# A change to a kernel

A Trainium2 kernel in Tile for eight cores. Each change is traced through the code before it is run; then its result is given, and at the end why.

## The inputs

From the reference program:

~~~python
D_MODEL = 1024
BATCH = 1
SEQ = 1024
DEPTH = 1
N_MIXERS = 2
N_LAYERS_A = (DEPTH + N_MIXERS - 1) // N_MIXERS
N_LAYERS_B = DEPTH // N_MIXERS
N_META = 16
D_RNN = D_MODEL
N_LRU_BLOCKS = 4
LRU_BLOCK = D_RNN // N_LRU_BLOCKS
CONV_WIDTH = 4
LRU_C = 8.0
HEAD_DIM = 64
N_Q_HEADS = D_MODEL // HEAD_DIM
N_KV_HEADS = 4
Q_PER_KV = N_Q_HEADS // N_KV_HEADS
WINDOW = 128
QKV_WIDTH = (N_Q_HEADS + 2 * N_KV_HEADS) * HEAD_DIM
N_BUCKETS = 32
MAX_EXACT = N_BUCKETS // 2
MAX_DISTANCE = WINDOW
N_EXPERTS = 64
TOP_K = 8
N_GROUPS = 8
TOPK_GROUPS = 4
D_EXPERT = 256
D_SHARED = 256
ROUTED_SCALE = 2.5
EXPERT_BLOCK = 256
ALPHA = (2 * DEPTH) ** 0.25
BETA = (8 * DEPTH) ** -0.25
LN_EPS = 1e-5
kernel_name = "hybrid_rglru_swa_sink_moe_deepnorm"
_drawn_inputs = setup_float32
def setup_float32(seed: int = 0) -> dict:
    key = jax.random.key(0)
    ks = jax.random.split(key, 24)
    f32 = jnp.float32
    nrm = lambda k, s, sc: jax.random.normal(k, s, f32) * sc
    u = jax.random.uniform(ks[8], (N_LAYERS_A, D_RNN), f32, minval=0.9, maxval=0.999)
    s8 = u ** (1.0 / LRU_C)
    a_param = jnp.log(s8) - jnp.log1p(-s8)
    return {
        "x": nrm(ks[0], (BATCH, SEQ, D_MODEL), 1.0),
        "meta_tokens": nrm(ks[1], (N_META, D_MODEL), 1.0),
        "rg_w_in": nrm(ks[2], (N_LAYERS_A, D_MODEL, 2 * D_RNN), D_MODEL ** -0.5),
        "rg_b_in": nrm(ks[3], (N_LAYERS_A, 2 * D_RNN), 0.01),
        "rg_conv_w": nrm(ks[4], (N_LAYERS_A, CONV_WIDTH, D_RNN), CONV_WIDTH ** -0.5),
        "rg_conv_b": nrm(ks[5], (N_LAYERS_A, D_RNN), 0.01),
        "rg_w_gates": nrm(ks[6], (N_LAYERS_A, N_LRU_BLOCKS, LRU_BLOCK, 2 * LRU_BLOCK), LRU_BLOCK ** -0.5),
        "rg_b_gates": nrm(ks[7], (N_LAYERS_A, N_LRU_BLOCKS, 2 * LRU_BLOCK), 0.01),
        "rg_a_param": a_param,
        "rg_w_out": nrm(ks[9], (N_LAYERS_A, D_RNN, D_MODEL), D_RNN ** -0.5 * BETA),
        "attn_w_qkv": nrm(ks[10], (N_LAYERS_B, D_MODEL, QKV_WIDTH), D_MODEL ** -0.5),
        "attn_sinks": nrm(ks[11], (N_LAYERS_B, N_Q_HEADS), 1.0),
        "attn_w_o": nrm(ks[12], (N_LAYERS_B, N_Q_HEADS * HEAD_DIM, D_MODEL), (N_Q_HEADS * HEAD_DIM) ** -0.5 * BETA),
        "rel_bias_table": nrm(ks[13], (N_BUCKETS, N_Q_HEADS), 0.5),
        "ln_gain": 1.0 + nrm(ks[14], (DEPTH, 2, D_MODEL), 0.02),
        "ln_bias": nrm(ks[15], (DEPTH, 2, D_MODEL), 0.02),
        "router_w": nrm(ks[16], (DEPTH, D_MODEL, N_EXPERTS), D_MODEL ** -0.5),
        "router_bias": nrm(ks[17], (DEPTH, N_EXPERTS), 0.01),
        "expert_w_gu": nrm(ks[18], (DEPTH, N_EXPERTS, D_MODEL, 2 * D_EXPERT), D_MODEL ** -0.5),
        "expert_w_down": nrm(ks[19], (DEPTH, N_EXPERTS, D_EXPERT, D_MODEL), D_EXPERT ** -0.5 * BETA),
        "shared_w_gu": nrm(ks[20], (DEPTH, D_MODEL, 2 * D_SHARED), D_MODEL ** -0.5),
        "shared_w_down": nrm(ks[21], (DEPTH, D_SHARED, D_MODEL), D_SHARED ** -0.5 * BETA),
    }
def setup_float32(seed=0):
    import zlib
    import numpy as np
    out = dict(_drawn_inputs(seed))
    spreads = {}
    factors = {'rg_b_gates': 16.76}
    for name, (base, spread) in spreads.items():
        noise = np.random.default_rng([zlib.crc32(name.encode()), seed]).standard_normal(out[name].shape)
        drawn = base * np.exp(spread * noise) if base else spread * noise
        out[name] = __import__('jax').numpy.asarray(drawn.astype(out[name].dtype))
    for name, factor in factors.items():
        out[name] = (out[name] * factor).astype(out[name].dtype)
    return out
def setup_inputs():
    return {k: jnp.asarray(v).astype(jnp.bfloat16) for k, v in setup_float32(0).items()}
~~~

## The kernel

This version passes the check below. Parts that the changes do not touch are left out, as marked.

~~~python
import concourse.bass as bass
from concourse.ap import dram_disjoint_views
from concourse import mybir
F16 = mybir.dt.float16
F32 = mybir.dt.float32
BF = mybir.dt.bfloat16
I32 = mybir.dt.int32
AF = mybir.ActivationFunctionType
OP = mybir.AluOpType
AX = mybir.AxisListType
P = 128
D = 1024
KD = 8
NC = 8
META = 16
PRE = 16
HALF = 512
L = PRE + HALF
NOIDX = 2000.0
EL = 8
FE = 256
ALPHA = 2.0 ** 0.25
EPS = 1e-5
# ... lines 24 to 29 stand in the diff
AHI = 1.1875
ALO = 2.0 ** 0.25 - AHI
GROUPS = [list(range(8))]
def input_shard_spec():
    return {
        "rg_conv_w": (None, None, ("core_a", "core_b")),
        "rg_conv_b": (None, ("core_a", "core_b")),
# ... lines 37 to 42 left out
def kernel(tc, ins, outs):
# ... lines 44 to 50 left out
    class Ordered:
# ... lines 52 to 55 left out
        def __getattr__(self, op):
            f = getattr(self.eng, op)
            def call(*a_, **k_):
                i_ = f(*a_, **k_)
# ... lines 60 to 66 left out
    PE, DV, AC, GP = Ordered(nc.tensor), Ordered(nc.vector), Ordered(nc.scalar), Ordered(nc.gpsimd)
    def bulk_dma(o, i, window=4, gate=None):
        ins_ = nc.sync.dma_start(out=o, in_=i)
        if gate is not None:
            tc.add_manual_dep(ins_.ins, gate.ins.name, SYNC, reason="bulk gate")
        bulk.append(ins_)
        if len(bulk) > window:
            tc.add_manual_dep(ins_.ins, bulk[-1 - window].ins.name, SYNC, reason="bulk window")
        return ins_
    with (
        tc.tile_pool(name="const", bufs=1) as cp,
        tc.tile_pool(name="wts", bufs=1) as wp,
        tc.tile_pool(name="dram", bufs=1, space=bass.MemoryType.DRAM) as dr,
        tc.tile_pool(name="ps", bufs=1, space=bass.MemoryType.PSUM) as pp,
    ):
        def bank(shape, tag, dt=F32):
            return pp.tile(shape, dt, name="bank_" + tag, tag=tag, bufs=BANKS[tag])
        zero = cp.tile([P, D], BF, name="zero")
        nc.vector.memset(zero[:, 0:512], 0.0)
        nc.gpsimd.memset(zero[:, 512:], 0.0)
        iota_i = cp.tile([P, CAP], I32, name="iota_i")
# ... lines 88 to 90 left out
        iota1 = cp.tile([P, CAP], F16, name="iota1")
        nc.vector.tensor_scalar(out=iota1[:], in0=iota_i[:], scalar1=1.0, scalar2=None, op0=OP.add)
        iota = cp.tile([P, CAP], F16, name="iota")
        nc.vector.tensor_copy(iota[:], iota_i[:])
        pidx = cp.tile([P, 1], F32, name="pidx")
        nc.vector.tensor_copy(pidx[:], pidx_i[:])
        ident = cp.tile([P, P], BF, name="ident")
        nc.vector.tensor_scalar(out=ident[:], in0=iota[:, 0:P], scalar1=pidx[:, 0:1], scalar2=None, op0=OP.is_equal)
        flag = cp.tile([P, 2], F32, name="flag")
        nc.vector.tensor_copy(flag[:], iota_i[:, 0:2])
        half1 = cp.tile([P, 2], F32, name="half1")
        h1all = dr.tile([1024, D], BF, name="h1all")
        acc = dr.tile([1024, D], BF, name="acc")
        hown = cp.tile([P, D], BF, name="hown")
        h1b = cp.tile([P, D], BF, name="h1b")
        lnp = cp.tile([P, 4, D], BF, name="lnp")
# ... lines 107 to 117 stand in the diff
        onesb = cp.tile([P, P], BF, name="onesb")
        nc.gpsimd.memset(onesb[:], 1.0)
        identA = cp.tile([P, P], BF, name="identA")
        nc.gpsimd.tensor_scalar(out=identA[:], in0=ident[:], scalar1=AHI, scalar2=None, op0=OP.mult)
        identB = cp.tile([P, P], BF, name="identB")
        nc.gpsimd.tensor_scalar(out=identB[:], in0=ident[:], scalar1=ALO, scalar2=None, op0=OP.mult)
        rwf = cp.tile([P, KD, 64], F32, name="rwf")
        G = cp.tile([P, KD, 64], F32, name="G")
        SC = cp.tile([P, 2, 64], F32, name="SC")
        onesf = cp.tile([P, P], F32, name="onesf")
        nc.gpsimd.memset(onesf[:], 1.0)
        prow = cp.tile([16, P], BF, name="prow")
        prowb = cp.tile([4, P], BF, name="prowb")
        prow2 = cp.tile([16, P], BF, name="prow2")
        prm = cp.tile([P, 36], F32, name="prm")
# ... lines 133 to 141 stand in the diff
            nc.sync.dma_start(out=xm[PRE:, :], in_=x[HALF - PRE:HALF, :])
            nc.sync.dma_start(out=xm[0:PRE, :], in_=ins["meta_tokens"][:, :])
            for j in range(2):
                nc.scalar.dma_start(out=prow[4 * j:4 + 4 * j, :], in_=ins["rg_conv_w"][0, :, j * P:(j + 1) * P])
            nc.scalar.dma_start(out=prow[8:10, :], in_=rows2(ins["rg_conv_b"][0]))
            nc.scalar.dma_start(out=prow[10:14, :], in_=rows2(ins["rg_b_gates"][0, 0]))
            nc.scalar.dma_start(out=prow[14:16, :], in_=rows2(ins["rg_a_param"][0]))
            pid = nc.sync.partition_id()
            pida = nc.scalar.partition_id()
            pidv = nc.vector.partition_id()
            pidp = nc.gpsimd.partition_id()
            blk = pid // 2
            half = pid % 2
            wv = ins["rg_w_in"][0].rearrange("(k p) f -> p k f", p=P)
            for i in range(3):
                bulk_dma(xs[:, i, :], x[bass.ds(half * HALF + i * P, P), :], **big)
            for q in range(2):
                bulk_dma(win[:, 4 * q:4 * q + 4, 0:2 * P], wv[:, 4 * q:4 * q + 4, bass.ds(blk * 256 + 1024, 256)], **big)
            bulk_dma(xs[:, 3, :], x[bass.ds(half * HALF + 3 * P, P), :], **big)
            bulk_dma(wg[:], ins["rg_w_gates"][0, 0].rearrange("(k p) f -> p k f", p=P), **big)
            bulk_dma(win[:, :, 2 * P:], wv[:, :, bass.ds(blk * 256, 256)], **big)
            bin2 = ins["rg_b_in"][0].rearrange("(t f) -> t f", t=2)
            for t in range(2):
                nc.scalar.dma_start(out=prowb[2 * t:2 * t + 2, :], in_=rows2(bin2[1 - t, bass.ds(pida // 2 * 256, 256)]))
            nc.scalar.dma_start(out=prow2[0:8, :], in_=rows2(ins["ln_gain"][0, 0]))
            nc.scalar.dma_start(out=prow2[8:16, :], in_=rows2(ins["ln_bias"][0, 0]))
            pre = [AC.preload_act_table_set("natural_log_exp_and_others")]
            bulk_dma(rw[:], ins["router_w"][0].rearrange("(k p) e -> p k e", p=P), **big)
            wov = ins["rg_w_out"][0].rearrange("(k p) f -> p k f", p=P)
            for q in range(8):
                bulk_dma(wout[:, q, :], wov[:, q, :])
            nc.scalar.dma_start(out=rb[:], in_=ins["router_bias"][0:1, :].to_broadcast([P, 64]))
# ... lines 174 to 189 stand in the diff
            diag = pa.tile([P, 2, 4, P], BF, name="diag")
            xr = pa.tile([P, 2, L + 3], BF, name="xr")
            xc = pa.tile([P, 2, L], BF, name="xc")
            sp = pa.tile([P, 24], F32, name="sp")
            e1 = pa.tile([P, CH], F32, name="e1")
            a = pa.tile([P, 2, L], F32, name="a")
            a2 = pa.tile([P, 2, L], F32, name="a2")
            bx = pa.tile([P, 2, L], F32, name="bx")
            hs = pa.tile([P, 2, L], F32, name="hs")
            ca = pa.tile([P, 2, L], BF, name="ca")
            y = pa.tile([P, 2, HALF], BF, name="y")
            pwm = bank([P, 512], "a")
# ... lines 202 to 212 left out
            pt = bank([P, KD, 2, PRE], "t", BF)
# ... lines 214 to 224 left out
            def load_tile(i):
                pt = bank([P, KD, P], "t", BF)
# ... lines 227 to 235 left out
            for i in range(3):
                pt = load_tile(i)
# ... lines 238 to 261 left out
            def gate_mm(c, j, t):
                cs = slice(*chunks[c])
                pg = bank([P, cs.stop - cs.start], "t")
# ... lines 265 to 301 left out
            pt = load_tile(3)
# ... lines 303 to 332 left out
            ccm = tc.collective(replica_groups=GROUPS, shared_outs=[zra[:], zrb[:]], sems=2)
            cc = ccm.__enter__()
# ... lines 335 to 349 left out
            hscan(0, 1)
            hscan(1, 1)
            zsf = zsb[:].bitcast(F32)
            for j in range(2):
                payload(0, 4, j, zsa, ca)
            na = cc.remote_dma_broadcast_einops(zra[:], zsa[:], remote_sem=cc.sems[0], rearrange="R p S t -> S p R t")
            DV.tensor_copy(zsf[:, :, P:], hs[:, :, L - 1].unsqueeze(1).to_broadcast([P, NC, 2]))
            for j in range(2):
                plast = payload(0, 4, j, zsb, hs)
            nb = cc.remote_dma_broadcast_einops(zrb[:].bitcast(F32), zsf, remote_sem=cc.sems[1], rearrange="R p S t -> S p R t")
            DV.tensor_copy(hown[:].unsqueeze(1), xs[:, bass.ds(pidv // 2, 1), :])
            GS = pa.tile([P, 2, 64], F32, name="GS")
            Wb = pa.tile([P, KD, 64], F32, name="Wb")
            GP.tensor_copy(rwf[:], rw[:])
            for k in range(KD):
                GP.tensor_scalar(out=G[:, k, :], in0=rwf[:, k, :], scalar1=prm[:, 20 + k:21 + k], scalar2=None, op0=OP.mult)
            GP.tensor_tensor(out=Wb[:], in0=rwf[:], in1=prm[:, 28:36].unsqueeze(2).to_broadcast([P, KD, 64]), op=OP.mult)
            po = [bank([P, 512], "g") for _ in range(2)]
            def resid(q):
                for i_, idm in enumerate((identA, identB)):
                    PE.matmul(po[q][:], idm[:], hown[:, q * 512:(q + 1) * 512], start=i_ == 0, stop=False)
            def ln_bcast(w_):
                for i_ in range(2):
                    for q in range(2):
                        row = (lrow, brow)[i_]
                        pb_ = bank([P, 512], "t")
                        PE.matmul(pb_[:], onesb[0:1, :], row[0:1, w_, q * 512:(q + 1) * 512], start=True, stop=True)
                        AC.copy(lnp[:, 2 * w_ + i_, q * 512:(q + 1) * 512], pb_[:])
            ln_bcast(0)
            warm(5)
            resid(0)
            resid(1)
            warm(2)
            cc.wait_inc(cc.sems[0], na, acquire=[zra[:]])
            cc.wait_inc(cc.sems[1], nb, acquire=[zrb[:]])
            ccm.__exit__(None, None, None)
            hin = cp.tile([P, 4, 2], F32, name="hin")
            hini = DV.tensor_scalar(out=hin[:], in0=zrb[:].bitcast(F32).rearrange("p (b h) f -> p b h f", h=2)[:, :, 0, P:], scalar1=half1[:, 0:1], scalar2=None, op0=OP.mult)
            zT = cp.tile([P, KD, P], BF, name="zT")
            za4 = zra[:].rearrange("p (b h) f -> p b h f", h=2)
            zb4 = zrb[:].rearrange("p (b h) f -> p b h f", h=2)
            for k in range(KD):
# ... lines 392 to 403 left out
            for n in range(4):
                bulk_dma(accv[:, n, :], zero[:], gate=hini)
        with tc.tile_pool(name="pm", bufs=1) as pm, tc.tile_pool(name="pw", bufs=2) as pw:
            identf = pm.tile([P, P], F32, name="identf")
            GP.tensor_copy(identf[:], ident[:])
            tri = pm.tile([P, P], F16, name="tri")
            DV.tensor_scalar(out=tri[:], in0=iota[:, 0:P], scalar1=pidx[:, 0:1], scalar2=None, op0=OP.is_gt)
            tril = pm.tile([P, P], BF, name="tril")
            DV.tensor_scalar(out=tril[:], in0=iota[:, 0:P], scalar1=pidx[:, 0:1], scalar2=None, op0=OP.is_lt)
            ones = pm.tile([P, P], F16, name="ones")
# ... lines 414 to 421 stand in the diff
            DV.tensor_scalar(out=tid[:], in0=tid[:], scalar1=pidx[:, 0:1], scalar2=None, op0=OP.add)
            DV.tensor_copy(B[:, :, :, 0], tid[:].unsqueeze(2).to_broadcast([P, NC, EL]))
            def finish_stats(st, gi):
                mv = pm.tile([P, 6], F32, name=f"mv{gi}")
                DV.bn_aggr(mv[:, 0:2], st[:].rearrange("p a b -> p (a b)"))
                DV.tensor_scalar(out=mv[:, 3:4], in0=mv[:, 1:2], scalar1=EPS, scalar2=None, op0=OP.add)
                GP.tensor_tensor(out=mv[:, 2:3], in0=mv[:, 3:4], in1=mhalf[:], op=OP.pow)
                DV.tensor_scalar(out=mv[:, 4:5], in0=mv[:, 0:1], scalar1=-1.0, scalar2=None, op0=OP.mult)
                return mv
            def apply_ln(zt, mv, gi, dst, q):
                sl = slice(q * 512, (q + 1) * 512)
                DV.scalar_tensor_tensor(out=zt[:, sl], in0=zt[:, sl], scalar=mv[:, 0:1], in1=lnp[:, gi, sl], op0=OP.subtract, op1=OP.mult)
                DV.scalar_tensor_tensor(out=dst[:, sl], in0=zt[:, sl], scalar=mv[:, 2:3], in1=lnp[:, gi + 1, sl], op0=OP.mult, op1=OP.add)
            zt = pm.tile([P, D], F32, name="zt", tag="zt")
            zTf = pm.tile([P, KD, P], F32, name="zTf", tag="zTf")
            st = pm.tile([P, 2, 6], F32, name="st0")
            lnw = wp.tile([P, D], F32, name="lnw", tag="wo")
            Wr = pm.tile([P, NC, EL], F32, name="Wr")
# ... lines 440 to 442 left out
            for q in range(2):
                sl = slice(q * 512, (q + 1) * 512)
# ... lines 445 to 448 left out
            for q in range(2):
                ptf[q] = bank([P, 4, P], "t")
                for k in range(4):
                    PE.transpose(ptf[q][:, k, :], zt[:, (4 * q + k) * P:(4 * q + k + 1) * P], identf[:])
                AC.copy(zTf[:, 4 * q:4 * q + 4, :], ptf[q][:])
            for k in range(KD):
                PE.matmul(pl[:], zTf[:, k, :], G[:, k, :], start=k == 0, stop=k == KD - 1)
            mv = pm.tile([P, 6], F32, name="mv0")
            DV.bn_aggr(mv[:, 0:2], st[:].rearrange("p a b -> p (a b)"))
            DV.tensor_scalar(out=mv[:, 3:4], in0=mv[:, 1:2], scalar1=EPS, scalar2=None, op0=OP.add)
            GP.tensor_tensor(out=mv[:, 2:3], in0=mv[:, 3:4], in1=mhalf[:], op=OP.pow)
            DV.tensor_scalar(out=mv[:, 4:5], in0=mv[:, 0:1], scalar1=-1.0, scalar2=None, op0=OP.mult)
            ccm = tc.collective(replica_groups=GROUPS, shared_outs=[*h1views, Wr[:]], sems=3)
            cc = ccm.__enter__()
            nh = []
            sl = [slice(0, 512), slice(512, D)]
            def ln_a(q):
                DV.scalar_tensor_tensor(out=lnw[:, sl[q]], in0=zt[:, sl[q]], scalar=mv[:, 0:1], in1=lnp[:, 0, sl[q]], op0=OP.subtract, op1=OP.mult)
            def ln_b(q):
                DV.scalar_tensor_tensor(out=h1b[:, sl[q]], in0=lnw[:, sl[q]], scalar=mv[:, 2:3], in1=lnp[:, 1, sl[q]], op0=OP.mult, op1=OP.add)
            def send_h1(q):
                nh.append(cc.remote_dma_broadcast_einops(h1v[q][:, :, sl[q]], h1b[:, sl[q]], remote_sem=cc.sems[q], repeat="R p d -> S p R d"))
            ln_a(0)
            ln_b(0)
            send_h1(0)
            ln_a(1)
            lg = pm.tile([P, 2, 64], F32, name="lg")
            DV.scalar_tensor_tensor(out=lg[:, 0, :], in0=SC[:, 0, :], scalar=mv[:, 4:5], in1=pl[:], op0=OP.mult, op1=OP.add)
            DV.scalar_tensor_tensor(out=lg[:, 1, :], in0=lg[:, 0, :], scalar=mv[:, 2:3], in1=SC[:, 1, :], op0=OP.mult, op1=OP.add)
            sc = pm.tile([P, 64], F32, name="sc")
            AC.activation(sc[:], lg[:, 1, :], AF.Tanh, scale=0.5)
            ln_b(1)
            DV.tensor_scalar(out=sc[:], in0=sc[:], scalar1=0.5, scalar2=0.5, op0=OP.mult, op1=OP.add)
# ... lines 482 to 503 left out
            W = pm.tile([P, 64], F32, name="W")
            wlast = DV.tensor_scalar(out=W[:], in0=ws[:], scalar1=wsum[:, 1:2], scalar2=2.5, op0=OP.mult, op1=OP.mult)
# ... lines 506 to 508 left out
            nw = cc.remote_dma_broadcast_einops(Wr[:], W[:].rearrange("p (s e) -> p s e", s=NC), remote_sem=cc.sems[2], rearrange="R p S e -> S p R e")
            send_h1(1)
            cc.wait_inc(cc.sems[0], nh[0], acquire=[h1views[0]])
            cc.wait_inc(cc.sems[1], nh[1], acquire=[h1views[1]])
            cc.wait_inc(cc.sems[2], nw, acquire=[Wr[:]])
            ccm.__exit__(None, None, None)
            def shared_expert():
                pth = bank([P, KD, P], "t", BF)
                for k in range(KD):
                    PE.transpose(pth[:, k, :], h1b[:, k * P:(k + 1) * P], ident[:])
                h1T = pm.tile([P, KD, P], BF, name="h1T")
                AC.copy(h1T[:], pth[:])
                psg = bank([P, 512], "g")
                for k in range(KD):
                    PE.matmul(psg[:], h1T[:, k, :], sgu[:, k, :], start=k == 0, stop=k == KD - 1)
                ssl = pm.tile([P, FE], F32, name="ssl")
                AC.activation(ssl[:], psg[:, 0:FE], AF.Silu)
                sact = pm.tile([P, FE], BF, name="sact")
                DV.tensor_tensor(out=sact[:], in0=psg[:, FE:], in1=ssl[:], op=OP.mult)
                psT = bank([P, 2, P], "a", BF)
                for f in range(2):
                    PE.transpose(psT[:, f, :], sact[:, f * P:(f + 1) * P], ident[:])
                AC.copy(sactT[:], psT[:])
            sactT = pm.tile([P, 2, P], BF, name="sactT")
            Wrf = Wr[:].rearrange("p s e -> p (s e)")
            mk = pm.tile([P, NC, EL], F16, name="mk")
            mkf = mk[:].rearrange("p s e -> p (s e)")
            mki = DV.tensor_scalar(out=mkf, in0=Wrf, scalar1=0.0, scalar2=None, op0=OP.is_gt)
            DV.tensor_copy(B[:, :, :, 1], Wr[:])
            ppos = bank([P, 2, 64], "m")
            PE.matmul(ppos[:, 0, :], tri[:], mkf, start=True, stop=False)
            for j in range(1, NC):
                PE.matmul(ppos[:, 0, j * EL:], ones[:], mkf[:, 0:(NC - j) * EL], start=False, stop=j == NC - 1)
            for s in range(NC):
                PE.matmul(ppos[:, 1, 0:EL], ones[:], mk[:, s, :], start=s == 0, stop=s == NC - 1)
# ... lines 544 to 560 stand in the diff
                DV.tensor_scalar(out=idx[:, 1:2], in0=mt[:, 0:1], scalar1=NOIDX, scalar2=None, op0=OP.add)
                return idx
            def gather(idx):
                xg = pw.tile([P, D], BF, name="xg", tag="xg", bufs=4)
                gi = GP.indirect_dma_start(out=xg[:], out_offset=None, in_=h1all[:], in_offset=bass.IndirectOffsetOnAxis(ap=idx[:, 0:1], axis=0))
                return xg, gi
            mo = [pm.tile([P, 2], F32, name=f"mo{q}") for q in range(2)]
            def plan_a(e, pos_, ov):
                A = pw.tile([P, NC, CAP], F16, name="A", tag="A", bufs=2)
                w_ = CAP if ov else CMAIN
                DV.tensor_tensor(out=A[:, :, 0:w_], in0=iota1[:, 0:w_].unsqueeze(1).to_broadcast([P, NC, w_]), in1=pos_[:, :, e:e + 1].to_broadcast([P, NC, w_]), op=OP.is_equal)
                return A
            def plan_b(e, A, ov):
                pmt = bank([P, 2, 2], "m")
                for s in range(NC):
                    PE.matmul(pmt[:, 0, :], A[:, s, 0:CMAIN], B[:, s, e, :], start=s == 0, stop=s == NC - 1)
                j = e % 4
                r = slice(32 * j, 32 * j + 32)
                if ov:
                    for s in range(NC):
                        PE.matmul(pmt[r, 1, :], A[:, s, CMAIN:CAP], B[:, s, e, :], start=s == 0, stop=s == NC - 1, tile_position=(0, 32 * j))
                mt = pw.tile([P, 2], F32, name="mt", tag="mt", bufs=12)
                DV.tensor_copy(mt[:], pmt[:, 0, :])
                idx = indices(mt)
                if ov:
                    DV.tensor_copy(mo[e // 4][r, :], pmt[r, 1, :])
                xg, gi = gather(idx)
                return dict(ex=[e], mt=mt, idx=idx, xg=xg, gi=gi)
            def plan_ov(q):
                idx = indices(mo[q])
                return dict(ex=[4 * q + j for j in range(4)], mt=mo[q], idx=idx, xg=gather(idx)[0])
            def stage1(b):
                pt = bank([P, KD, P], "t", BF)
                for k in range(KD):
                    PE.transpose(pt[:, k, :], b["xg"][:, k * P:(k + 1) * P], ident[:])
                xgT = pw.tile([P, KD, P], BF, name="xgT", tag="xgT", bufs=2)
# ... lines 597 to 602 stand in the diff
                    yield e, slice(j * P // n_, (j + 1) * P // n_), ({} if n_ == 1 else dict(tile_position=(0, j * P // n_)))
            def stage2(b):
# ... lines 605 to 611 stand in the diff
                DV.scalar_tensor_tensor(out=act[:], in0=pg[:, FE:], scalar=b["mt"][:, 1:2], in1=sl_[:], op0=OP.mult, op1=OP.mult)
                b["act"] = act
            def dedup(b):
                idx = b["idx"]
                tk = pw.tile([P, 4], F32, name="tk", tag="tk", bufs=2)
                DV.tensor_scalar(out=tk[:, 0:1], in0=b["mt"][:, 0:1], scalar1=NOIDX, scalar2=None, op0=OP.add)
                ptk = bank([P, P], "m")
                PE.matmul(ptk[:], tk[:, 0:1].to_broadcast([P, P]), identf[:], start=True, stop=True)
                same = pw.tile([P, P], BF, name="same", tag="same", bufs=2)
                DV.tensor_scalar(out=same[:], in0=ptk[:], scalar1=tk[:, 0:1], scalar2=None, op0=OP.is_equal)
                junk = pw.tile([P, P], BF, name="junk", tag="junk", bufs=1)
# ... lines 623 to 627 left out
            def stage3a(b):
                act = b["act"]
                pa_ = bank([P, 2, P], "a", BF)
                for f in range(2):
                    PE.transpose(pa_[:, f, :], act[:, f * P:(f + 1) * P], ident[:])
                actT = pw.tile([P, 2, P], BF, name="actT", tag="actT", bufs=2)
                DV.tensor_copy(actT[:], pa_[:])
                b["actT"] = actT
            def stage3b(b):
                actT = b["actT"]
                yt = pw.tile([P, D], BF, name="yt", tag="yt", bufs=3)
                for q in range(2):
# ... lines 640 to 646 stand in the diff
                        AC.copy(yt[:, 512:], py[:])
                b["yt"] = yt
                if "same" not in b:
                    scatter(b)
            def stage4(b):
                yt = b["yt"]
                yd = pw.tile([P, D], BF, name="yd", tag="yt", bufs=3)
                for q in range(2):
                    pd = bank([P, 512], "y")
                    PE.matmul(pd[:], b["same"][:], yt[:, q * 512:(q + 1) * 512], start=True, stop=True)
# ... lines 657 to 662 left out
            def scatter(b):
                GP.indirect_dma_start(out=acc[:], out_offset=bass.IndirectOffsetOnAxis(ap=b["idx"][:, 1:2], axis=0), in_=b["yt"][:], in_offset=None, compute_op=OP.add, bounds_check=1023, oob_is_err=False)
            order = [0, 1, 2, 3, "o0", 4, 5, 6, 7, "o1"]
            run = [0, 1, 2, 3, 4, 5, 6, 7, 9, 8]
            AHEAD = 3
            blocks = []
            As = {}
            def make_a(i):
                if i < len(order) and isinstance(order[i], int):
                    As[i] = plan_a(order[i], pos, True)
            def make_b(i):
                if i < len(order):
# ... lines 675 to 685 stand in the diff
            make_a(1)
            make_b(1)
            warm(4)
# ... lines 689 to 695 stand in the diff
            for q in range(4):
                bulk_dma(sgu[:, 2 * q:2 * q + 2], sgv[:, 2 * q:2 * q + 2], gate=g0)
            sdv = ins["shared_w_down"][0].rearrange("(k p) f -> p k f", p=P)
            for q in range(2):
                bulk_dma(sdn[:, q], sdv[:, q], gate=g0)
            stage1(blocks[0])
            nb_ = len(order)
            for i in range(nb_ + 2):
                cur = blocks[run[i]] if i < nb_ else None
# ... lines 705 to 711 stand in the diff
                if prev2 and "same" in prev2:
                    stage4(prev2)
                make_a(i + AHEAD + 1)
                if cur:
# ... lines 716 to 737 stand in the diff
            for q in range(2):
                sl = slice(q * 512, (q + 1) * 512)
                for i_, idm in enumerate((identA, identB)):
                    nc.tensor.matmul(pf[q][:], idm[:], h1b[:, sl], start=i_ == 0, stop=False)
                for f in range(2):
                    nc.tensor.matmul(pf[q][:], sactT[:, f, :], sdn[:, f, sl], start=False, stop=False)
# ... lines 744 to 753 stand in the diff
                    nc.tensor.matmul(pf[q][:], ident[:], rc[q][:, r, :], start=False, stop=r == NC - 1)
# ... lines 755 to 772 stand in the diff
~~~

## The check

Each version is built for the chip and then run in the instruction-level simulator with its race detector on. The run must end, and the outputs must be finite and agree with the reference within bounds. A version can fail by a data race, a semaphore race, a deadlock, NaN or inf, wrong values, a read of memory that it has not written, or a refusal by the build. The simulator fills memory that was never written with NaN and refuses most reads of bytes that still belong to an earlier tile. Tile gives a tile its slot at its first write; tiles of one tag take their slots in the order in which the code first writes them, while other ready work may be reordered; a deadlock over slots is found when the kernel is built.

## Change 1, to the kernel above

~~~diff
--- before.py
+++ after.py
@@ -24,6 +24,7 @@
 CMAIN = 128
 COV = 32
 CAP = CMAIN + COV
+MAGIC = 12582912.0
 CH = 400
 ALL8 = ("core_a", "core_b", "hbm")
 BANKS = {"t": 2, "g": 2, "y": 2, "a": 1, "m": 1}
@@ -107,11 +108,11 @@
         rb = cp.tile([P, 64], BF, name="rb")
         rw = cp.tile([P, KD, 64], BF, name="rw")
         wout = wp.tile([P, KD, D], BF, name="wout", tag="wo")
-        dn = [wp.tile([P, 2, D], BF, name=f"dn{e}") for e in range(EL)]
+        gu_all = wp.tile([P, EL, KD, 512], BF, name="gu_all")
+        dn_all = wp.tile([P, EL, 2, D], BF, name="dn_all")
         PAY = 2 * P + 4
         zsa = wp.tile([P, NC, 2 * P], BF, name="zsa", tag="sdn")
-        zsb = wp.tile([P, NC, PAY], BF, name="zsb", tag="gu5")
-        zra = wp.tile([P, NC, 2 * P], BF, name="zra", tag="gu4")
+        zra = wp.tile([P, NC, 2 * P], BF, name="zra")
         zrb = wp.tile([P, NC, PAY], BF, name="zrb", tag="sgu")
         lrow = cp.tile([1, 2, D], BF, name="lrow")
         brow = cp.tile([1, 2, D], BF, name="brow")
@@ -133,9 +134,10 @@
         pa_pool = tc.tile_pool(name="pa", bufs=1)
         with pa_pool as pa:
             x = ins["x"][0]
-            xs = wp.tile([P, 4, D], BF, name="xs", tag="gu6")
+            xs = pa.tile([P, 4, D], BF, name="xs")
+            zsb = pa.tile([P, NC, PAY], BF, name="zsb")
             xm = pa.tile([2 * PRE, D], BF, name="xm")
-            win = wp.tile([P, KD, 4 * P], BF, name="win", tag="gu7")
+            win = gu_all[:, 7]
             wg = pa.tile([P, 2, 512], BF, name="wg")
             big = dict(window=100)
             rows2 = lambda ap: ap.rearrange("(j p) -> j p", p=P)
@@ -174,16 +176,14 @@
             nc.scalar.dma_start(out=lrow[:], in_=ins["ln_gain"][0].rearrange("(o a) d -> o a d", o=1))
             nc.scalar.dma_start(out=brow[:], in_=ins["ln_bias"][0].rearrange("(o a) d -> o a d", o=1))
             accv = acc[:].rearrange("(n p) d -> p n d", p=P)
-            gu = []
             def load_expert(e, gate=None):
-                g_ = wp.tile([P, KD, 512], BF, name=f"gu{e}", tag=f"gu{e}")
-                gu.append(g_)
+                g_ = gu_all[:, e]
                 gv = ins["expert_w_gu"][0, e].rearrange("(k p) f -> p k f", p=P)
                 for q in range(4):
                     bulk_dma(g_[:, 2 * q:2 * q + 2], gv[:, 2 * q:2 * q + 2], gate=gate)
                 dv = ins["expert_w_down"][0, e].rearrange("(k p) f -> p k f", p=P)
                 for q in range(2):
-                    bulk_dma(dn[e][:, q], dv[:, q], gate=gate)
+                    bulk_dma(dn_all[:, e, q], dv[:, q], gate=gate)
             load_expert(0)
             load_expert(1)
             hT = pa.tile([P, KD, L], BF, name="hT")
@@ -414,8 +414,12 @@
             GP.memset(ones[:], 1.0)
             mhalf = pm.tile([P, 1], F32, name="mhalf")
             GP.memset(mhalf[:], -0.5)
-            thr = pm.tile([P, 8], F32, name="thr")
-            DV.tensor_scalar(out=thr[:], in0=iota_i[:, 0:8], scalar1=float(P), scalar2=float(CAP), op0=OP.mult, op1=OP.add)
+            iof = pm.tile([P, EL], F32, name="iof")
+            DV.tensor_copy(iof[:], iota_i[:, 0:EL])
+            on8 = pm.tile([P, EL], F32, name="on8")
+            GP.memset(on8[:], 1.0)
+            rr = pm.tile([P, 1], F32, name="rr")
+            GP.memset(rr[:], 0.0)
             B = pm.tile([P, NC, EL, 2], F16, name="B")
             tid = pm.tile([P, NC], F32, name="tid")
             DV.tensor_scalar(out=tid[:], in0=iota_i[:, 0:NC], scalar1=128.0, scalar2=-NOIDX, op0=OP.mult, op1=OP.add)
@@ -544,17 +548,60 @@
             pos = pm.tile([P, NC, EL], F16, name="pos")
             posf = pos[:].rearrange("p s e -> p (s e)")
             DV.scalar_tensor_tensor(out=posf, in0=ppos[:, 0, :], scalar=1.0, in1=mkf, op0=OP.add, op1=OP.mult)
-            rnd = pm.tile([P, 2], F32, name="rnd")
+            tot = pm.tile([P, EL], F32, name="tot")
+            DV.tensor_copy(tot[:], ppos[:, 1, 0:EL])
+            cx = pm.tile([P, 6, EL], F32, name="cx")
             rndi = pm.tile([P, 1], I32, name="rndi")
-            posr = pm.tile([P, NC, EL], F16, name="posr")
-            posrf = posr[:].rearrange("p s e -> p (s e)")
-            DV.reduce_max(rnd[:, 0:1], ppos[:, 1, 0:EL], axis=AX.X)
-            rcmp = pm.tile([P, 8], F32, name="rcmp")
-            def rounds():
-                DV.tensor_scalar(out=rcmp[:], in0=thr[:], scalar1=rnd[:, 0:1], scalar2=None, op0=OP.is_lt)
-                DV.reduce_sum(rnd[:, 1:2], rcmp[:], axis=AX.X)
-                DV.tensor_copy(rndi[:], rnd[:, 1:2])
-                DV.tensor_scalar(out=posrf, in0=posf, scalar1=-float(CAP), scalar2=None, op0=OP.add)
+            def lo_counts():
+                DV.tensor_scalar(out=cx[:, 0], in0=tot[:], scalar1=float(CAP), scalar2=0.0, op0=OP.subtract, op1=OP.max)
+                DV.tensor_scalar(out=cx[:, 1], in0=cx[:, 0], scalar1=1.0 / P, scalar2=63.5 / P, op0=OP.mult, op1=OP.add)
+                DV.tensor_scalar(out=cx[:, 1], in0=cx[:, 1], scalar1=MAGIC, scalar2=MAGIC, op0=OP.add, op1=OP.subtract)
+                DV.tensor_tensor_scan(out=cx[:, 2], data0=on8[:], data1=cx[:, 1], initial=0.0, op0=OP.mult, op1=OP.add)
+                DV.tensor_tensor(out=cx[:, 3], in0=cx[:, 2], in1=cx[:, 1], op=OP.subtract)
+                DV.tensor_copy(rndi[:], cx[:, 2, EL - 1:EL])
+            lo = dict(mt=pm.tile([P, 2], F32, name="lomt"), idx=pm.tile([P, 2], I32, name="loidx"), xgT=pm.tile([P, KD, P], BF, name="loxgT"))
+            loe = pm.tile([P, 1], I32, name="loe")
+            def lo_plan_a(V):
+                t3 = pm.tile([P, 2, NC, EL], F32, name="lot3")
+                val = pm.tile([P, NC, 1], F32, name="loval")
+                Bs = pm.tile([P, NC, 2], F16, name="loB")
+                ef = pm.tile([P, 1], F32, name="loef")
+                V.tensor_scalar(out=cx[:, 4], in0=cx[:, 2], scalar1=rr[:, 0:1], scalar2=None, op0=OP.is_gt)
+                V.scalar_tensor_tensor(out=cx[:, 4], in0=cx[:, 3], scalar=rr[:, 0:1], in1=cx[:, 4], op0=OP.is_le, op1=OP.mult)
+                V.tensor_scalar(out=cx[:, 5], in0=cx[:, 3], scalar1=rr[:, 0:1], scalar2=float(P), op0=OP.subtract, op1=OP.mult)
+                V.tensor_scalar(out=cx[:, 5], in0=cx[:, 5], scalar1=-float(CAP), scalar2=None, op0=OP.add)
+                me = cx[:, 4].unsqueeze(1).to_broadcast([P, NC, EL])
+                V.tensor_tensor(out=t3[:, 0], in0=pos[:], in1=cx[:, 5].unsqueeze(1).to_broadcast([P, NC, EL]), op=OP.add)
+                V.tensor_tensor(out=t3[:, 0], in0=t3[:, 0], in1=me, op=OP.mult)
+                V.tensor_tensor(out=t3[:, 1], in0=Wr[:], in1=me, op=OP.mult)
+                V.reduce_sum(val[:, :, 0], t3[:, 0], axis=AX.X)
+                V.tensor_copy(Bs[:, :, 0], tid[:])
+                with nc.allow_low_precision("one nonzero term"):
+                    V.reduce_sum(Bs[:, :, 1], t3[:, 1], axis=AX.X)
+                V.tensor_tensor(out=cx[:, 0], in0=cx[:, 4], in1=iof[:], op=OP.mult)
+                V.reduce_sum(ef[:], cx[:, 0], axis=AX.X)
+                V.tensor_copy(loe[:], ef[:])
+                V.tensor_scalar(out=rr[:], in0=rr[:], scalar1=1.0, scalar2=None, op0=OP.add)
+                val16 = pm.tile([P, NC, 1], F16, name="loval16")
+                V.tensor_copy(val16[:], val[:])
+                A = pw.tile([P, NC, CAP], F16, name="A", tag="A", bufs=2)
+                V.tensor_tensor(out=A[:, :, 0:CMAIN], in0=iota1[:, 0:CMAIN].unsqueeze(1).to_broadcast([P, NC, CMAIN]), in1=val16[:].to_broadcast([P, NC, CMAIN]), op=OP.is_equal)
+                return A, Bs
+            def lo_plan_b(A, Bs, V, T, G_):
+                pmt = bank([P, 2], "m")
+                for s in range(NC):
+                    T.matmul(pmt[:], A[:, s, 0:CMAIN], Bs[:, s, :], start=s == 0, stop=s == NC - 1)
+                V.tensor_copy(lo["mt"][:], pmt[:])
+                idx = lo["idx"]
+                V.tensor_scalar(out=idx[:, 0:1], in0=lo["mt"][:, 0:1], scalar1=NOIDX, scalar2=1023.0, op0=OP.add, op1=OP.min)
+                V.tensor_scalar(out=idx[:, 1:2], in0=lo["mt"][:, 0:1], scalar1=NOIDX, scalar2=None, op0=OP.add)
+                lo["xg"] = gather(idx)[0]
+            def lo_stage1(T, S):
+                pt = bank([P, KD, P], "t", BF)
+                for k in range(KD):
+                    T.transpose(pt[:, k, :], lo["xg"][:, k * P:(k + 1) * P], ident[:])
+                for q in range(2):
+                    S.copy(lo["xgT"][:, 4 * q:4 * q + 4], pt[:, 4 * q:4 * q + 4])
             def indices(mt):
                 idx = pw.tile([P, 2], I32, name="idx", tag="idx", bufs=12)
                 DV.tensor_scalar(out=idx[:, 0:1], in0=mt[:, 0:1], scalar1=NOIDX, scalar2=1023.0, op0=OP.add, op1=OP.min)
@@ -597,6 +644,8 @@
                 for q in range(2):
                     AC.copy(xgT[:, 4 * q:4 * q + 4], pt[:, 4 * q:4 * q + 4])
                 b["xgT"] = xgT
+            def wsel(w, e, k):
+                return w[:, e, k] if isinstance(e, int) else w[:, bass.ds(e, 1), k].rearrange("p o f -> p (o f)")
             def parts(b):
                 n_ = len(b["ex"])
                 for j, e in enumerate(b["ex"]):
@@ -605,7 +654,7 @@
                 pg = bank([P, 512], "g")
                 for k in range(KD):
                     for e, r, kw in parts(b):
-                        PE.matmul(pg[r, :], b["xgT"][:, k, r], gu[e][:, k, :], start=k == 0, stop=k == KD - 1, **kw)
+                        PE.matmul(pg[r, :], b["xgT"][:, k, r], wsel(gu_all, e, k), start=k == 0, stop=k == KD - 1, **kw)
                 sl_ = pw.tile([P, FE], F32, name="sl_", tag="sl", bufs=2)
                 act = pw.tile([P, FE], BF, name="act", tag="act", bufs=2)
                 AC.activation(sl_[:], pg[:, 0:FE], AF.Silu)
@@ -640,7 +689,7 @@
                     py = bank([P, 512], "y")
                     for f in range(2):
                         for e, r, kw in parts(b):
-                            PE.matmul(py[r, :], actT[:, f, r], dn[e][:, f, q * 512:(q + 1) * 512], start=f == 0, stop=f == 1, **kw)
+                            PE.matmul(py[r, :], actT[:, f, r], wsel(dn_all, e, f)[:, q * 512:(q + 1) * 512], start=f == 0, stop=f == 1, **kw)
                     if q == 0:
                         DV.tensor_copy(yt[:, 0:512], py[:])
                     else:
@@ -675,11 +724,11 @@
                     o = order[i]
                     blocks.append(plan_b(o, As[i], True) if isinstance(o, int) else plan_ov(int(o[1])))
             pwm = bank([P, 512], "y")
-            for n in range(4, 8):
-                bulk_dma(accv[:, n, :], zero[:], gate=wlast)
             make_a(0)
             make_b(0)
             g0 = blocks[0]["gi"]
+            for n in range(4, 8):
+                bulk_dma(accv[:, n, :], zero[:], gate=g0)
             for e in range(3, EL):
                 load_expert(e, g0)
             warm(5)
@@ -689,7 +738,6 @@
             make_a(2)
             make_b(2)
             make_a(3)
-            rounds()
             sgu = wp.tile([P, KD, 512], BF, name="sgu", tag="sgu")
             sdn = wp.tile([P, 2, D], BF, name="sdn", tag="sdn")
             sgv = ins["shared_w_gu"][0].rearrange("(k p) f -> p k f", p=P)
@@ -705,7 +753,7 @@
                 prev = blocks[run[i - 1]] if 0 < i <= nb_ else None
                 prev2 = blocks[run[i - 2]] if i > 1 else None
                 make_b(i + AHEAD)
-                if i + 1 < nb_:
+                if 0 < i and i + 1 < nb_:
                     stage1(blocks[run[i + 1]])
                 if prev:
                     stage3a(prev)
@@ -716,22 +764,33 @@
                     if len(cur["ex"]) > 1:
                         dedup(cur)
                     stage2(cur)
+                if i == 0:
+                    stage1(blocks[run[1]])
                 if prev:
                     stage3b(prev)
+                if i == 5:
+                    lo_counts()
+                    lo_ab = lo_plan_a(DV)
+                if i == 6:
+                    lo_plan_b(*lo_ab, DV, PE, GP)
+                if i == 7:
+                    lo_stage1(PE, AC)
+                if i == nb_:
+                    shared_expert()
             for o in (PE, DV, AC, GP):
                 o.on = False
-            nr = nc.values_load(rndi[0:1, 0:1], min_val=0, max_val=8)
-            with tc.For_i(0, nr, 1):
-                for e in range(EL):
-                    b = plan_b(e, plan_a(e, posr, False), False)
-                    stage1(b)
-                    stage2(b)
-                    stage3a(b)
-                    stage3b(b)
-                nc.vector.tensor_scalar(out=posrf, in0=posrf, scalar1=-float(P), scalar2=None, op0=OP.add)
-            rc = [wp.tile([P, NC, 512], BF, name=f"rc{q}", tag=f"gu{q}") for q in range(2)]
+            nr = nc.values_load(rndi[0:1, 0:1], min_val=0, max_val=64)
+            with tc.For_i(0, nr, 1) as it:
+                with tc.If(it > 0):
+                    ab = lo_plan_a(nc.vector)
+                    lo_plan_b(*ab, nc.vector, nc.tensor, nc.gpsimd)
+                    lo_stage1(nc.tensor, nc.scalar)
+                lo["ex"] = [nc.tensor.value_load(loe[0:1, 0:1], min_val=0, max_val=EL - 1)]
+                stage2(lo)
+                stage3a(lo)
+                stage3b(lo)
+            rc = [gu_all[:, q] for q in range(2)]
             accs = acc[:].rearrange("(s p) d -> p s d", p=P)
-            shared_expert()
             z2 = pm.tile([P, D], F32, name="z2", tag="zt")
             st2 = pm.tile([P, 2, 6], F32, name="st2")
             pf = [bank([P, 512], "g") for _ in range(2)]
@@ -744,10 +803,10 @@
             pwm2 = bank([P, 512], "a")
             for _ in range(8):
                 nc.tensor.matmul(pwm2[:], zero[:, 0:P], zero[:, 0:512], start=True, stop=True)
-            with tc.collective(replica_groups=GROUPS, shared_outs=[rc[0][:], rc[1][:]], sems=2) as cc:
-                ns = [cc.remote_dma_broadcast_einops(rc[q][:], accs[:, :, q * 512:(q + 1) * 512], remote_sem=cc.sems[q], rearrange="R p S d -> S p R d") for q in range(2)]
+            with tc.collective(replica_groups=GROUPS, shared_outs=[rc[0], rc[1]], sems=2) as cc:
+                ns = [cc.remote_dma_broadcast_einops(rc[q], accs[:, :, q * 512:(q + 1) * 512], remote_sem=cc.sems[q], rearrange="R p S d -> S p R d") for q in range(2)]
                 for q in range(2):
-                    cc.wait_inc(cc.sems[q], ns[q], acquire=[rc[q][:]])
+                    cc.wait_inc(cc.sems[q], ns[q], acquire=[rc[q]])
             for q in range(2):
                 sl = slice(q * 512, (q + 1) * 512)
                 for r in range(NC):
@@ -755,18 +814,18 @@
                 nc.vector.bn_stats(st2[:, q, :], pf[q][:])
             mv2 = finish_stats(st2, 2)
             h2 = [pm.tile([P, 512], BF, name=f"h2{q}") for q in range(2)]
-            fin = [wp.tile([P, NC, 512], BF, name=f"fin{q}", tag=f"gu{2 + q}") for q in range(2)]
-            ccm = tc.collective(replica_groups=GROUPS, shared_outs=[fin[0][:], fin[1][:]], sems=2)
+            fin = [gu_all[:, 2 + q] for q in range(2)]
+            ccm = tc.collective(replica_groups=GROUPS, shared_outs=[fin[0], fin[1]], sems=2)
             cc = ccm.__enter__()
             ns = []
             for q in range(2):
                 sl = slice(q * 512, (q + 1) * 512)
                 nc.vector.scalar_tensor_tensor(out=z2[:, sl], in0=pf[q][:], scalar=mv2[:, 0:1], in1=lnp[:, 2, sl], op0=OP.subtract, op1=OP.mult)
                 nc.vector.scalar_tensor_tensor(out=h2[q][:], in0=z2[:, sl], scalar=mv2[:, 2:3], in1=lnp[:, 3, sl], op0=OP.mult, op1=OP.add)
-                ns.append(cc.remote_dma_broadcast_einops(fin[q][:], h2[q][:], remote_sem=cc.sems[q], repeat="R p d -> S p R d"))
-            for q in range(2):
-                cc.wait_inc(cc.sems[q], ns[q], acquire=[fin[q][:]])
+                ns.append(cc.remote_dma_broadcast_einops(fin[q], h2[q][:], remote_sem=cc.sems[q], repeat="R p d -> S p R d"))
+            for q in range(2):
+                cc.wait_inc(cc.sems[q], ns[q], acquire=[fin[q]])
             ccm.__exit__(None, None, None)
             for q in range(2):
                 for h in range(2):
-                    nc.sync.dma_start(out=out[0, h * HALF:(h + 1) * HALF, q * 512:(q + 1) * 512].rearrange("(b p) d -> p b d", p=P), in_=fin[q][:].rearrange("p (b h) d -> p b h d", h=2)[:, :, h, :])
+                    nc.sync.dma_start(out=out[0, h * HALF:(h + 1) * HALF, q * 512:(q + 1) * 512].rearrange("(b p) d -> p b d", p=P), in_=fin[q].rearrange("p (b h) d -> p b h d", h=2)[:, :, h, :])
~~~

### Trace

1. The diff, hunk by hunk.
 - `MAGIC` is added.
 - Eight `gu{e}` slots become `gu_all`, and the `dn` list becomes `dn_all`. `zsb` leaves tag `gu5`, and `zra` leaves `gu4` for its own tag.
 - `xs` leaves `gu6` for pool `pa`, `zsb` joins it there, and `win` becomes `gu_all[:, 7]`.
 - `load_expert` writes slices.
 - `thr` goes; `iof`, `on8` and `rr` come.
 - `rounds()` is replaced by `tot`, `cx`, `lo_counts`, `lo_plan_a`, `lo_plan_b` and `lo_stage1`.
 - `wsel` selects weights in stages 2 and 3b.
 - The gate of the zero fill of `acc` rows 4..7 becomes `g0`.
 - At i=0 stage1 moves after stage2. Left-over planning goes at i=5, 6 and 7, and `shared_expert` at i=10.
 - The dynamic loop runs one block per trip. `rc` and `fin` become slices of `gu_all`.

2. Do the counts give the right number of blocks? `cx[:,0]` is max(tot-160, 0). Then c/128 + 63.5/128 is rounded by adding and subtracting 1.5·2^23. c=0 gives 0.496, so 0; c=1 gives 0.504, so 1; c=128 gives 1.496, so 1; c=129 gives 1.504, so 2. VectorE computes in fp32 internally according to the Trainium skill (VectorE: DVE Perf Modes). The scan with `on8` as multiplier is a running sum, `cx[:,3]` is the exclusive start, and `rndi` is the total. This closes.

3. Is the right expert picked per trip? With r=`rr`, `cx[:,4]` is (end > r)·(start <= r), one expert or none. `cx[:,5]` is (start-r)·128-160, so in an expert's first block position 161 becomes 1 and matches the first `iota1`. Unselected tokens have pos 0 and stay negative. All values are integers of magnitude below 2048, exact in `val16`. If no block exists, `val` is 0, nothing matches, mt is 0, and the gather index is min(2000, 1023). That is in bounds. Closed.

4. Does the hoisted plan agree with the loop? `rr` is memset to 0, the plan at i=5 uses 0 and leaves 1. Trip 0 skips `tc.If(it > 0)` and uses `lo["xgT"]`, `lo["mt"]`, `lo["idx"]` and `loe` from the hoisted plan. Trip 1 replans with rr=1 and rewrites all four before stage2. Each name has a writer before its read, and `loe` is written before `value_load`. With nr=0 the body is skipped. The numbers agree.

5. Slots of tag `A` (2). At i=4 `make_a(8)` writes; at i=5 `make_b(8)` reads it, `make_a(9)` is an overflow entry and allocates nothing, and then the left-over `A` is written. It is read at i=6. No cycle.

6. Slots of tag `xg` (4). At i=6 blocks 7 and 8 are outstanding, `make_b(9)` adds one, `stage1(7)` retires one, and `lo_plan_b` adds one: three. At i=7 block 9 and the left-over are transposed, and at i=8 block 8. No wait needs a later release.

7. Bank `m` has one buffer. `ppos` is read by `pos` and by the new copy into `tot`, both before the first `pmt`. Later users (plans, `dedup` at i=4 and 8, `lo_plan_b` at i=6 and again in the dynamic loop) come one after another in code order, each evacuated by VectorE. `shared_expert` at i=10 uses `t`, `g` and `a` once each, after that trip's stage3a has read `a`. `sgu` and `sdn` are loaded behind `g0`, well before. Closed.

8. Operands. The fp16 `reduce_sum` into `Bs` sits inside `allow_low_precision`. `lo_plan_b` reads PSUM on VectorE only, and GpSimd only gathers. `wsel` with a register gives a one-expert slice merged to [P, f], with partitions from dim 0. No illegal operand shows.

9. Can a peer's write into `rc` strike weights still being read? `shared_outs=[rc[0], rc[1]]` names the same tile that the matmuls read, so the overlap is visible to dependency tracking, where formerly a slot release did the work. `fin` takes experts 2 and 3 in the same manner. `win` is read before expert 7 is loaded, on the same bytes of one tile. The zero fill of `acc` still precedes the first scatter through `acc`. Nothing unordered appears.

10. Does it fit? Formerly `xs`, `zsb` and `zra` rode in the expert slots; now they add 8192 + 4160 + 4096 = 16448 bytes per partition while `gu_all` still takes all 64 KiB. That is large, so the peak with `pa` open is added up.
 - wp: `gu_all` 65536, `dn_all` 32768, tag `wo` 16384, tag `sdn` 4096, `zra` 4096, tag `sgu` 8192. Sum 131072.
 - cp: `zero` 2048, the iotas 1280, `ident` 256, `hown` and `h1b` 4096, `lnp` 8192, `rb` and `rw` 1152, `onesb` and `identA`/`identB` 768, `rwf` and `G` 4096, `SC` and `onesf` 1024, three prow tiles 768, `prm` 144, `lrow` and `brow` 8192, `hin` 32, `zT` 2048. Sum 34096. One-row tiles still reserve their bytes on all partitions.
 - pa: `xs` 8192, `zsb` 4160, `xm` and `wg` 4096, `hT` 8448, `diag` 2048, `xr` 2124, `xc` 2112, `sp` and `e1` 1696, four F32 tiles 16896, `ca` 2112, `y` 2048, `GS` and `Wb` 2560. Sum 56492.

11. The total is 131072 + 34096 + 56492 = 221660 bytes, about 216.5 KiB, and left-out tiles can only raise it. The Trainium skill (SBUF, State Buffer) gives 224 KiB active per partition and about 208 KiB, 212992 bytes, after the descriptor scratch. This kernel issues indirect DMAs from GpSimd, which use that ring. The excess is about 8.7 KB. The kernel before stood at 205212 printed bytes, under the limit, so the count agrees with its passing.

12. Is there any sharing that lowers the peak? Every `pa` tile shown has its own name and `bufs=1`; `wp` and `cp` remain open over `pa`; only `pm` and `pw` reuse its space. A tagged slot takes the largest of its tiles, so `sgu` counts 8192 although `zrb` needs 4160. Nothing printed lowers the sum. A scratch reservation smaller than 16 KiB by at least the excess would let it fit, and no printed line sets one.

13. Weighing. The left-over arithmetic, the slots and the slice reuse all close. The one open fault is space, met on every schedule before any instruction runs. The forecast is a refusal by the build for lack of SBUF, with doubt resting on the actual size of the scratch reservation.

Verdict before the run: the build refuses it (chance of passing: 42 in 100).

### Result

The version was refused by the build.

~~~text
ValueError: Not enough space for pool "pa" with 55.1875 kb per partition, max_allocated=0 in MemoryType.SB. There was 46.40625 kb per partition left
Pool allocated at kernel.py:153
~~~

## Trying a fix

Steps 10 and 11 found this fault. The message's 55.1875 kb is pool "pa", 56512 bytes beside step 10's 56492, and 46.40625 kb is the 47520 bytes left beside `wp` and `cp`, so 8992 are missing. The repair puts `xs` and `zra` back on late experts' weight bytes.

~~~diff
--- before.py
+++ after.py
@@ -113,5 +113,5 @@
         PAY = 2 * P + 4
         zsa = wp.tile([P, NC, 2 * P], BF, name="zsa", tag="sdn")
-        zra = wp.tile([P, NC, 2 * P], BF, name="zra")
+        zra = dn_all[:, 7].rearrange("p f (s d) -> p (f s) d", d=2 * P)
         zrb = wp.tile([P, NC, PAY], BF, name="zrb", tag="sgu")
         lrow = cp.tile([1, 2, D], BF, name="lrow")
@@ -135,5 +135,5 @@
         with pa_pool as pa:
             x = ins["x"][0]
-            xs = pa.tile([P, 4, D], BF, name="xs")
+            xs = gu_all[:, 6].rearrange("p (a b) f -> p a (b f)", b=2)
             zsb = pa.tile([P, NC, PAY], BF, name="zsb")
             xm = pa.tile([2 * PRE, D], BF, name="xm")
@@ -560,5 +560,5 @@
                 DV.tensor_tensor(out=cx[:, 3], in0=cx[:, 2], in1=cx[:, 1], op=OP.subtract)
                 DV.tensor_copy(rndi[:], cx[:, 2, EL - 1:EL])
-            lo = dict(mt=pm.tile([P, 2], F32, name="lomt"), idx=pm.tile([P, 2], I32, name="loidx"), xgT=pm.tile([P, KD, P], BF, name="loxgT"))
+            lo = dict(mt=pm.tile([P, 2], F32, name="lomt"), idx=pm.tile([P, 2], I32, name="loidx"), xgT=pm.tile([P, KD, P], BF, name="loxgT", tag="zTf"))
             loe = pm.tile([P, 1], I32, name="loe")
             def lo_plan_a(V):
~~~

"pa" falls by 8192 to 48320 bytes and the room left rises by 4096 to 51616, so it fits with 3296 over. Experts 6 and 7 are loaded behind `g0`, after `xs` and `zra` are read. `pm` and `pw` print about 50100 bytes and left-out tiles add more, so `loxgT` takes the dead `zTf` slot and saves 2048. The risks are the rearranged views, the dynamic index into `xs`, and a later fault that the refusal hid. Chance of passing: 66 in 100.

The patched version passed the check.

The patched version passed the check; it was not run on a chip. The pass confirms that `pa` now fits and that the views of `gu_all` and `dn_all` are accepted. The patch cures the fault for the check and keeps the merged weights and the one-block loop. It gives up the separate storage of `xs`, `zra` and `loxgT`. No run tested the `tag="zTf"` hunk alone, so its need is not proven.

## Why change 1 failed

The rule comes from the message: a pool must fit in what the pools still open leave. In the unchanged kernel `tag="gu6"`, `tag="gu5"` and `tag="gu4"` protected these lines, because `xs`, `zsb` and `zra` borrowed expert slots before the experts were loaded. Merging the slots into `gu_all` ended the borrowing without freeing a byte. Moving `xs` alone would stay 800 bytes short, so at least 800 bytes more have to be saved in the open pools, and the patch takes `zra`.

On a chip. The build refuses this version, so no program exists and nothing reaches a chip.

The trace in hindsight. The forecast of a refusal was right, for the right cause. Steps 10 and 11 decided it, and their sums hold for the tiles listed.

Step 1 is wrong in "zero fill of `acc` rows 4..7": these are the 128-row blocks n = 4 to 7, rows 512 to 1023. Step 11's "excess is about 8.7 KB" (8668 bytes) is low, partly because step 10 left out `pidx`, `flag`, `half1`, padding and possibly unprinted tiles.

The doubt in step 13 over the scratch is settled as likely: about 208 KiB less the room that the message leaves is about 165,400, only a few hundred bytes above the 165168 counted for `wp` and `cp`. The patched version keeps the left-over arithmetic of steps 2 and 3 and passed with it.

To carry over. When tiles that borrowed a tagged slot get storage of their own because the slots were merged into one tile, add up in bytes every pool open at that point, padding included, against the usable space per partition.
